# A change to a kernel

A Trainium2 kernel in raw Bass. Each change is traced through the code before it is run; then its result is given, and at the end why.

## The inputs

From the reference program:

~~~python
D_MODEL = 1024
BATCH = 1
SEQ = 256
DEPTH = 2
N_EVEN = (DEPTH + 1) // 2
N_ODD = DEPTH // 2
MIX_WIDTH = D_MODEL
HEAD_DIM = 64
GMLP_GROUPS = 4
GMLP_CHUNK = 128
GMLP_DIM = MIX_WIDTH // 2 // GMLP_GROUPS
GMLP_WIDTH = GMLP_GROUPS * GMLP_DIM
MOBA_HEADS = (MIX_WIDTH // 2) // HEAD_DIM
MOBA_WIDTH = MOBA_HEADS * HEAD_DIM
MOBA_BLOCK = 256
MOBA_TOPK = 3
MOBA_Q_BLOCK = 64
ROPE_THETA = 500000.0
ROPE_DIM = HEAD_DIM // 4
SB_HEADS = MIX_WIDTH // HEAD_DIM
SB_Q_BLOCK = 128
PEER_HEADS = 8
PEER_NKEYS = 128
PEER_NEXPERTS = PEER_NKEYS * PEER_NKEYS
PEER_DKEY = 256
PEER_TOPK = 16
PEER_TOKEN_CHUNK = 128
EVEN_IN = 2 * GMLP_WIDTH + 3 * MOBA_WIDTH
ODD_IN = 3 * SB_HEADS * HEAD_DIM
EPS = 1e-6
kernel_name = "hybrid_gmlp_moba_stickbreak_peer"
_drawn_inputs = setup_inputs
def setup_inputs(seed: int = 0) -> dict:
    key = jax.random.key(seed)
    ks = jax.random.split(key, 20)
    nrm = jax.random.normal
    f32 = jnp.float32
    D = D_MODEL
    return {
        "x": nrm(ks[0], (BATCH, SEQ, D), f32),
        "c": nrm(ks[1], (BATCH, D), f32),
        "w_mod": nrm(ks[2], (DEPTH, D, 6 * D), f32) * (0.5 * D ** -0.5),
        "b_mod": nrm(ks[3], (DEPTH, 6 * D), f32) * 0.02,
        "norm_mix": 1.0 + 0.02 * nrm(ks[4], (DEPTH, D), f32),
        "norm_ffn": 1.0 + 0.02 * nrm(ks[5], (DEPTH, D), f32),
        "even_w_in": nrm(ks[6], (N_EVEN, D, EVEN_IN), f32) * D ** -0.5,
        "gmlp_v_gain": 1.0 + 0.02 * nrm(ks[7], (N_EVEN, GMLP_GROUPS, GMLP_DIM), f32),
        "gmlp_w_s": nrm(ks[8], (N_EVEN, GMLP_GROUPS, GMLP_CHUNK, GMLP_CHUNK), f32) * GMLP_CHUNK ** -0.5,
        "gmlp_b_s": 1.0 + 0.02 * nrm(ks[9], (N_EVEN, GMLP_GROUPS, GMLP_CHUNK), f32),
        "moba_q_gain": 1.0 + 0.02 * nrm(ks[10], (N_EVEN, HEAD_DIM), f32),
        "moba_k_gain": 1.0 + 0.02 * nrm(ks[11], (N_EVEN, HEAD_DIM), f32),
        "even_w_out": nrm(ks[12], (N_EVEN, MIX_WIDTH, D), f32) * MIX_WIDTH ** -0.5,
        "odd_w_in": nrm(ks[13], (N_ODD, D, ODD_IN), f32) * D ** -0.5,
        "odd_w_out": nrm(ks[14], (N_ODD, MIX_WIDTH, D), f32) * MIX_WIDTH ** -0.5,
        "peer_w_q": nrm(ks[15], (DEPTH, D, PEER_HEADS * PEER_DKEY), f32) * D ** -0.5,
        "peer_subkeys": nrm(ks[16], (DEPTH, PEER_HEADS, 2, PEER_NKEYS, PEER_DKEY // 2), f32) * (PEER_DKEY // 2) ** -0.5,
        "peer_u": nrm(ks[17], (DEPTH, PEER_NEXPERTS, D), f32) * D ** -0.5,
        "peer_v": nrm(ks[18], (DEPTH, PEER_NEXPERTS, D), f32),
    }
def setup_inputs(seed=0):
    import zlib
    import numpy as np
    out = dict(_drawn_inputs(seed))
    spreads = {}
    factors = {'gmlp_v_gain': 4.157, 'gmlp_b_s': 3.329, 'moba_q_gain': 5.358, 'moba_k_gain': 5.675}
    for name, (base, spread) in spreads.items():
        noise = np.random.default_rng([zlib.crc32(name.encode()), seed]).standard_normal(out[name].shape)
        drawn = base * np.exp(spread * noise) if base else spread * noise
        out[name] = __import__('jax').numpy.asarray(drawn.astype(out[name].dtype))
    for name, factor in factors.items():
        out[name] = (out[name] * factor).astype(out[name].dtype)
    return out
~~~

## The kernel

This version passes the check below. Parts that the changes do not touch are left out, as marked.

~~~python
from contextlib import ExitStack
import numpy as np
import concourse.bass as bass
from concourse import mybir
D, T, P = 1024, 256, 128
C = D // P
TT = T // P
HEADS, TOPK, NKEYS = 8, 16, 128
SLOTS = HEADS * TOPK
MODC = 6 * C
HALF = NKEYS // 2
GROUP, STEP = 4, 8
STEPS = T // STEP
EVEN_T, ODD_T, OUT_T, WQ_T = 20, 24, 8, 16
GM = 4
LAYERS = 2
ROPE_HALF, HEAD = 8, 64
EPS = 1e-6
NEG = -1e30
RAW = 4
MOD_FIRST, MOD_MIX, MOD_WQ, MOD_ALL = C, 20, 4, LAYERS * MODC // 2
BEFORE_D = MOD_FIRST + MOD_MIX + MOD_WQ
class Count:
    def __init__(self):
        self.n = 0
    def add(self, k=1):
        self.n += k
        return self.n
class Body:
    def __init__(self, eng, sem):
        self.eng, self.sem, self.n = eng, sem, 0
    def seq(self, ins):
        self.n += 1
        ins.then_inc(self.sem, 1)
        self.wait()
    def go(self, ins):
        self.n += 1
        ins.then_inc(self.sem, 1)
    def wait(self, back=0):
        self.eng.wait_ge(self.sem, self.n - back)
    def end(self):
        self.eng.sem_clear(self.sem)
        self.n = 0
class Tile:
    def __init__(self, first, dyn=0):
        self.st, self.dyn = first, dyn
        self.slot, self.pair = first % RAW, first % 2
    def count(self, k=0):
        return self.st + k + self.dyn
    def loaded(self):
        return 16 * (self.st // RAW + 1) + (16 // RAW) * self.dyn
    def has(self, k):
        return self.st >= k or not isinstance(self.dyn, int)
def program(nc, A, O):
    f32, f32r, u32, bf16 = mybir.dt.float32, mybir.dt.float32r, mybir.dt.uint32, mybir.dt.bfloat16
    ALU, ACT, AX = mybir.AluOpType, mybir.ActivationFunctionType, mybir.AxisListType
    ctx = ExitStack()
    with ctx:
        def sb(name, shape, dt=f32):
            return ctx.enter_context(nc.sbuf_tensor(name, shape, dt))
        def sem(name):
            return ctx.enter_context(nc.semaphore(name))
        arena = sb("arena", [P, NKEYS * T])
# ... lines 64 to 73 left out
        iota8 = sb("iota8", [P, NKEYS, STEP], bf16)
        ident, ones, iota = sb("ident", [P, P]), sb("ones", [P, P]), sb("iota", [P, P])
        kept_c = nc.dram_tensor("kept_c", (1, D), f32, kind="Internal").ap()
        modv = sb("modv", [P, LAYERS, MODC])
# ... lines 78 to 82 left out
        gainA = sb("gainA", [P, C])
        small = sb("small", [P, 64])
        def carve(at):
            place = [at]
# ... lines 87 to 117 left out
        assert at_high[0] <= 30720
        subk = carve(30720)[0](2 * HEADS, P)
        AFTER_NORM = NKEYS * T // 2 + 2 * C * T + 2 * T
        scores = carve(AFTER_NORM)[0](HEADS, TT, 2, P)
        qT = carve(AFTER_NORM + 4096)[0](2 * HEADS, T)
        high, at_high = carve(AFTER_NORM + 4096)
        cur, cur2 = high(TT, 2, P), high(TT, 2, P)
        v16, i16 = high(TT, 2, TOPK), high(TT, 2, TOPK, dt=u32)
        cand, cand2 = high(TT, TOPK, TOPK), high(TT, TOPK, TOPK)
        best, pos = high(TT, TOPK), high(TT, TOPK, dt=u32)
        posA, posB = high(TT, TOPK, dt=u32), high(TT, TOPK, dt=u32)
        keys, places = high(TT, 2, TOPK), high(TT, 2, TOPK)
        eq, picked = high(TT, TOPK, TOPK), high(TT, TOPK)
        bestS, keyI, keyJ = high(TT, HEADS, TOPK), high(TT, HEADS, TOPK), high(TT, HEADS, TOPK)
        ssum = high(TT, HEADS)
        rest = high(T)
        assert at_high[0] <= 30720
        ysb = carve(NKEYS * T // 2)[0](TT, D)
        bank = [ctx.enter_context(nc.psum_tensor(f"bank{b}", [P, 512], f32)) for b in range(8)]
        def stream_bank(t):
            return bank[4 + t.slot][:, 0:T]
        def norm_bank(k):
            return bank[0 if k == 2 else 2]
        const_in, mix_in, subk_in = sem("const_in"), sem("mix_in"), sem("subk_in")
# ... lines 142 to 151 left out
        exp_c, c_ready, c_kept, c_back = sem("exp_c"), sem("c_ready"), sem("c_kept"), sem("c_back")
# ... lines 153 to 159 left out
        z_ln, sp_ready, cum_ready = sem("z_ln"), sem("sp_ready"), sem("cum_ready")
        cur_ready, cur_used, picks_ready, keys_done = (sem(n) for n in (
            "cur_ready", "cur_used", "picks_ready", "keys_done"))
        sc_ready, sc_used, best_ready, bexp, gates_ready, routeT = (sem(n) for n in (
            "sc_ready", "sc_used", "best_ready", "bexp", "gates_ready", "routeT"))
# ... lines 165 to 172 left out
                n += tiles
                a += tiles if by == "a" else 0
            base.append(b)
            acts.append(ae)
        SRC = [{"proj": A["even_in"], "out": A["even_out"]}, {"proj": A["odd_in"], "out": A["odd_out"]}]
        MHI = 2 * C + 1
        block = ctx.enter_context(nc.Block())
        @block.sync
        def _(sp):
            def load(t, src):
                if t.has(RAW):
                    sp.wait_ge(lo_done, t.count(1 - RAW))
                sp.dma_start(raw[:, t.slot, :], src).then_inc(raw_in[t.slot], 16)
            def load_all(src, first, count, body=RAW):
                with sp.Fori(0, count // body) as i:
                    for s in range(body):
                        load(Tile(first + s, i * body), src[i * body + s])
            sp.dma_start(cact, A["c"].broadcast_to([P, D])).then_inc(c_in, 16)
            def load_mod(q):
                if q >= 4:
                    sp.wait_ge(mod_used, 2 * (q - 3))
                sp.dma_start(modw[:, q % 4, :, :], A["w_mod"][q]).then_inc(mod_first_in[q % 4], 16)
            for q in range(4):
                load_mod(q)
            for dst, name in ((xT[:, :, :], "xT"), (norms[:, :, :, :], "norms"), (bmod[:, :, :], "bmod"),
                              (ident[:, :], "ident"), (ones[:, :], "ones"), (iota[:, :], "iota")):
                sp.dma_start(dst, A[name]).then_inc(const_in, 16)
            for l in range(LAYERS):
                b = base[l]
                proj, out = SRC[l]["proj"], SRC[l]["out"]
                if l == 0:
                    for q in range(4, MOD_FIRST):
                        load_mod(q)
                for s in range(RAW):
                    load(Tile(b["proj"] + s), proj[s])
                if l:
                    sp.wait_ge(x_ready, 16)
                mix = [(maskKQ, "maskKQ"), (negU, "negU"), (negones, "negones")] if l else [
                    (vg.rearrange("p a b -> p (a b)"), "v_gain"), (bs.rearrange("p a b -> p (a b)"), "b_s"),
                    (wsT, "wsT"), (gmask, "gmask"), (blk64, "blk64"), (rotM, "rotM"), (ropeC, "ropeC"),
                    (ropeS, "ropeS"), (maskQK, "maskQK"), (small[:, 0:2], "qk_gain")]
                for dst, name in mix:
                    src = A[name].broadcast_to([P, GM * P]) if name in ("v_gain", "b_s") else A[name]
                    sp.dma_start(dst, src).then_inc(mix_in, 16)
                sp.dma_start(subk, A["subkeys"][l]).then_inc(subk_in, 16)
                for s in range(RAW, EVEN_T if l == 0 else ODD_T):
                    load(Tile(b["proj"] + s), proj[s])
                load_all(out, b["out"], OUT_T)
                load_all(A["w_q"][l], b["wq"], WQ_T)
                load_all(A["u"][l], b["u"], NKEYS)
                load_all(A["v"][l], b["v"], NKEYS)
            sp.wait_ge(x_ready, 32)
            sp.dma_start(O["y"], xT[:, :, :]).then_inc(out_done, 16)
            sp.wait_ge(out_done, 16)
        MIX0, MIX1 = 16 * 10, 16 * 13
        @block.gpsimd
        def _(pool):
            def load_mod(q, dyn=0):
                pool.wait_ge(mod_used, 2 * (q - 3 + dyn))
                pool.dma_start(modw[:, q % 4, :, :], A["w_mod"][q + dyn]).then_inc(mod_in[q % 4], 16)
            body = Body(pool, pool_own)
            def pick_keys(l):
                shape = [P, TT, TOPK, TOPK]
                row = iota[:, 0:TOPK].unsqueeze(1).unsqueeze(1).broadcast_to(shape)
                with pool.Fori(0, HEADS) as i:
                    pool.wait_ge(picks_ready, HEADS * l + 1 + i)
                    for q, key in enumerate((keyI, keyJ)):
                        body.seq(pool.tensor_tensor(eq, row, places[:, :, q, :].unsqueeze(3).broadcast_to(shape),
                                                    ALU.subtract))
                        body.seq(pool.tensor_scalar(eq, eq, 0.0, None, ALU.is_equal))
                        body.seq(pool.tensor_tensor(eq, eq, keys[:, :, q, :].unsqueeze(2).broadcast_to(shape),
                                                    ALU.mult))
                        n = TOPK // 2
                        while n > 1:
                            body.seq(pool.tensor_tensor(eq[:, :, :, 0:n], eq[:, :, :, 0:n], eq[:, :, :, n:2 * n],
                                                        ALU.add))
                            n //= 2
                        body.seq(pool.tensor_tensor(picked, eq[:, :, :, 0], eq[:, :, :, 1], ALU.add))
                        ins = pool.tensor_copy(key[:, :, bass.ds(i, 1), :].squeeze(2), picked)
                        if q == 0:
                            body.seq(ins)
                        else:
                            ins.then_inc(keys_done, 1)
                    body.end()
            pool.wait_ge(c_ready, 1)
            pool.dma_start(kept_c, cact[0:1, :]).then_inc(c_kept, 16)
            with pool.Fori(0, (MOD_MIX + MOD_WQ) // 4) as i:
                for s in range(4):
                    load_mod(MOD_FIRST + s, 4 * i)
            pick_keys(0)
            pool.wait_ge(tile_done, base[0]["v"] + HALF)
            pool.wait_ge(c_kept, 16)
            pool.dma_start(cact, kept_c.broadcast_to([P, D])).then_inc(c_back, 16)
            with pool.Fori(0, (MOD_ALL - BEFORE_D) // 4) as i:
                for s in range(4):
                    load_mod(BEFORE_D + s, 4 * i)
            pick_keys(1)
        @block.scalar
        def _(act):
            own = Count()
            def hi(t):
                act.wait_ge(raw_in[t.slot], t.loaded())
                if t.has(2):
                    act.wait_ge(tile_done, t.count(-1))
                act.activation(whi[:, t.pair, :], raw[:, t.slot, :], ACT.Copy).then_inc(hi_done, 1)
            def evac(t, out, func=ACT.Copy, scale=1.0):
                act.wait_ge(tile_done, t.count(1))
                src = stream_bank(t)
                if len(out.shape) == 3:
                    src = src.rearrange("p (a b) -> p a b", a=TT)
                act.activation(out, src, func, scale=scale).then_inc(act_evac, 1)
            def square(k, c):
                if k:
                    act.wait_ge(x_ready, 8 * (k - 1) + c + 1)
                act.activation(sq[:, c, :], xT[:, c, :], ACT.Square).then_inc(sq_ready, 1)
            def power(out, src, scale, done):
                act.activation(out, src, ACT.Ln, bias=eps[:, 0:1], scale=scale).then_inc(act_own, 1)
                act.wait_ge(act_own, own.add())
                act.activation(out, out, ACT.Exp, scale=-0.5).then_inc(done, 1)
            def norm(l, w):
                k, sh = 2 * l + w, 3 * C * w
                act.preload_act_table_set("natural_log_exp_and_others")
                act.wait_ge(ss_ready, k + 1)
                power(rs, norm_bank(k)[:, 0:T], 1.0 / D, rs_ready)
                for c in range(C):
                    act.wait_ge(h_ready, 8 * k + c + 1)
                    act.activation(mhi[:, c, :], hf[:, c, :], ACT.Identity,
                                   bias=modv[:, l, sh + c:sh + c + 1]).then_inc(mhi_ready, 1)
            act.preload_act_table_set("natural_log_exp_and_others")
            act.wait_ge(c_in, 16)
            act.activation(junk, cact, ACT.Exp, scale=-1.0).then_inc(act_own, 1)
            act.wait_ge(act_own, own.add())
            act.activation(junk, junk, ACT.Ln, bias=1.0).then_inc(act_own, 1)
            act.wait_ge(act_own, own.add())
            act.activation(junk, junk, ACT.Exp, scale=-1.0).then_inc(exp_c, 1)
            act.wait_ge(const_in, 16 * 6)
            act.wait_ge(eps_ready, 1)
            for c in range(C):
                square(0, c)
            for l in range(LAYERS):
                b = base[l]
                if l:
                    for c in range(C):
                        square(2, c)
                norm(l, 0)
                pj = b["proj"]
                outs = []
                if l == 0:
                    outs += [(gv[:, :, g, :], ACT.Gelu_apprx_tanh, 1.0) for g in range(GM)]
                    outs += [(uT[:, g, :], ACT.Gelu_apprx_tanh, 1.0) for g in range(GM)]
                pairs = 4 if l == 0 else 8
                for p in range(pairs):
                    q_to = qk_raw if l == 0 else qk
                    outs += [(q_to[:, p % 2, 0, :], ACT.Copy, 0.125 if l else 1.0), (q_to[:, p % 2, 1, :], ACT.Copy, 1.0),
                             (vbuf[:, p % 2, :, :], ACT.Copy, 1.0)]
                first = len(outs) - 3 * pairs
                if l:
                    act.preload_act_table_set("natural_log_exp_and_others")
                def step(s):
                    if s < len(outs):
                        hi(Tile(pj + s))
                    if 2 <= s < len(outs) + 2:
                        k = s - 2 - first
                        if k >= 6:
                            act.wait_ge(y_ready, 4 * l + k // 3 - 1)
                        evac(Tile(pj + s - 2), *outs[s - 2])
                for s in range(first + 3):
                    step(s)
                    if l == 0 and s == 6:
                        act.wait_ge(gvar, 1)
                        power(small[:, 16:24], small[:, 8:16], 1.0 / P, gsd)
                for p in range(pairs):
                    s, e = first + 3 * p + 3, 4 * l + p + 1
# ... lines 346 to 386 left out
                def wq(s, dyn, lag=True):
                    hi(Tile(b["wq"] + s, dyn))
                    if lag:
                        evac(Tile(b["wq"] + s - 2, dyn), qT[:, s - 2 + dyn, :])
# ... lines 391 to 395 left out
                for s in range(WQ_T - 2, WQ_T):
                    evac(Tile(b["wq"] + s), qT[:, s, :])
                for h in range(HEADS):
                    act.wait_ge(sc_ready, HEADS * l + h + 1)
                    act.activation(scores[:, h, :, :, :].rearrange("p a b c -> p (a b c)"), bank[h % 4][:, :],
                                   ACT.Copy).then_inc(sc_used, 1)
                def u_step(s, dyn, lag=True):
                    hi(Tile(b["u"] + s, dyn))
                    if lag:
                        evac(Tile(b["u"] + s - 2, dyn), arena[:, bass.ds((s - 2) * T + dyn * T, T)],
                             ACT.Gelu_apprx_tanh)
                def next_head(h):
                    act.wait_ge(cur_used, HEADS * l + h)
                    act.activation(cur, scores[:, bass.ds(h, 1), :, :, :].squeeze(1), ACT.Copy).then_inc(cur_ready, 1)
                act.wait_ge(sc_used, HEADS * (l + 1))
                act.activation(cur, scores[:, 0, :, :, :], ACT.Copy).then_inc(cur_ready, 1)
                for s in range(8):
# ... lines 413 to 440 left out
        def _(dve):
            own = Count()
            def seq(ins):
                ins.then_inc(dve_own, 1)
                dve.wait_ge(dve_own, own.add())
            def lo(t):
                dve.wait_ge(hi_done, t.count(1))
                dve.tensor_tensor(wlo[:, t.pair, :], raw[:, t.slot, :], whi[:, t.pair, :].bitcast(f32),
                                  ALU.subtract).then_inc(lo_done, 1)
            def mod_rows(q, col, dyn=0, rows=(0, 1)):
                if q < MOD_FIRST:
                    dve.wait_ge(mod_first_in[q % 4], 16 * (q // 4 + 1))
                elif rows[0] == 0:
                    dve.wait_ge(mod_in[q % 4], 16 * ((q - MOD_FIRST) // 4 + 1) + 4 * dyn)
                for r in rows:
                    if q or r:
                        dve.wait_ge(mod_used, 2 * (q + dyn) + r)
                    dve.scalar_tensor_tensor(junk, modw[:, q % 4, r, :], 1.0, cact, ALU.mult, ALU.mult,
                                             accum_out=col[:, r:r + 1]).then_inc(mod_used, 1)
            def mod_add(a, b_, src):
                seq(dve.tensor_tensor(modv[:, :, :].rearrange("p a b -> p (a b)")[:, a:b_], src[:, a:b_],
                                      bmod[:, :, :].rearrange("p a b -> p (a b)")[:, a:b_], ALU.add))
            def mod_col(q):
                return modt[:, 2 * q:2 * q + 2]
# ... lines 465 to 479 left out
            dve.wait_ge(const_in, 16 * 6)
            dve.tensor_scalar(eps[:, :], ones[:, 0:1], EPS, None, ALU.mult).then_inc(eps_ready, 1)
            dve.tensor_copy(iota8[:, :, :], iota[:, :].unsqueeze(2).broadcast_to([P, NKEYS, STEP]))
            dve.wait_ge(exp_c, 1)
# ... lines 484 to 489 left out
            for l in range(LAYERS):
# ... lines 491 to 495 left out
                def step(s):
                    if s < (EVEN_T if l == 0 else ODD_T):
                        lo(Tile(pj + s))
                    if mods and s >= 2:
                        q = mods.pop(0)
                        mod_rows(q, mod_col(q))
                if l == 0:
# ... lines 503 to 508 left out
                    seq(dve.tensor_tensor(gsq, gvf, gvf, ALU.mult))
                    dve.tensor_reduce(small[:, 8:16], gsq, AX.X, ALU.add).then_inc(gvar, 1)
                    step(6)
                    step(7)
                    dve.wait_ge(gsd, 1)
                    seq(dve.tensor_tensor(vn.rearrange("p a b c -> p (a b) c"), gvf,
                                          small[:, 16:24].unsqueeze(2).broadcast_to([P, 8, P]), ALU.mult))
                    dve.tensor_tensor(vn, vn, vg.unsqueeze(1).broadcast_to([P, TT, GM, P]),
                                      ALU.mult).then_inc(vn_ready, 1)
# ... lines 518 to 532 left out
                for p in range(pairs):
                    s, e = first + 3 * p + 3, 4 * l + p + 1
                    step(s)
                    if l == 0:
                        step(s + 1)
                        dve.wait_ge(qsd, p + 1)
                        for r in range(2):
                            ins = dve.scalar_tensor_tensor(qn[:, r, :], qk_raw[:, p % 2, r, :], small[:, r:r + 1],
                                                           rstd[:, r, :], ALU.mult, ALU.mult)
                        ins.then_inc(qn_ready, 1)
# ... lines 543 to 549 left out
                        step(s + 2)
                        mx, rsum = small[:, 32:36], small[:, 36:40]
                        SEG = ((0, P), (P, 384))
                        dve.wait_ge(z_ready, e)
# ... lines 554 to 568 left out
                                                        None, ALU.mult)
                        ins.then_inc(p_ready, 1)
                    else:
                        step(s + 1)
                        dve.wait_ge(z_ln, p + 1)
                        for h in range(2):
                            dve.scalar_tensor_tensor(st_[:, h, :], bank[h][:, 0:384], 0.0, pr[:, h, :], ALU.max,
                                                     ALU.add).then_inc(sp_ready, 1)
                        step(s + 2)
                assert not mods
                if l == 0:
                    dve.wait_ge(mod_used, 2 * (MOD_FIRST + MOD_MIX))
                    mod_add(2 * C, MODC, modt)
                dve.wait_ge(mhi_ready, MHI * l + C + 1)
                dve.tensor_tensor(mlo[:, :, :], yT, mhi[:, :, :].bitcast(f32), ALU.subtract).then_inc(m_ready, 1)
                for s in range(OUT_T + 2):
                    if s < OUT_T:
                        lo(Tile(b["out"] + s))
                    if s >= 2:
                        t, c = Tile(b["out"] + s - 2), s - 2
                        dve.wait_ge(tile_done, t.count(1))
                        dve.scalar_tensor_tensor(xT[:, c, :], stream_bank(t), modv[:, l, 2 * C + c:2 * C + c + 1],
                                                 xT[:, c, :], ALU.mult, ALU.add).then_inc(x_ready, 1)
                norm(l, 1)
                if l == 0:
                    for s in range(2 * MOD_WQ):
                        lo(Tile(b["wq"] + s))
                        q = MOD_FIRST + MOD_MIX + s // 2
                        mod_rows(q, mod_col(q), rows=(s % 2,))
                with dve.Fori(2 * MOD_WQ // 4 if l == 0 else 0, WQ_T // 4) as i:
                    for s in range(4):
                        lo(Tile(b["wq"] + s, 4 * i))
                body = Body(dve, dve_body)
                dve.wait_ge(sc_used, HEADS * (l + 1))
                with dve.Fori(0, HEADS) as i:
                    tiles = [Tile(b["u"] + s, 8 * i) for s in range(8)]
                    def lists(op, items, used=None):
                        n = len(items)
                        for k, item in enumerate(items):
                            body.wait(n - 1 if n <= body.n else 0)
                            ins = op(*item)
                            ins.then_inc(used, 1) if used is not None and k == n - 1 else body.go(ins)
                    def top8(c1, c2, top, idx):
                        return dve.max(top[:, 0:8], c1)
                    def drop8(c1, c2, top, idx):
                        return dve.match_replace(c2, top[:, 0:8], c1, -3e38)
                    def place8(c1, c2, top, idx):
                        return dve.max_index(idx[:, 0:8], top[:, 0:8], c1)
                    def next8(c1, c2, top, idx):
                        return dve.max(top[:, 8:16], c2)
                    def place16(c1, c2, top, idx):
                        return dve.max_index(idx[:, 8:16], top[:, 8:16], c2)
                    four = [(cur[:, a, q, :], cur2[:, a, q, :], v16[:, a, q, :], i16[:, a, q, :])
                            for a in range(TT) for q in range(2)]
                    two = [(cand[:, a, :, :].rearrange("p a b -> p (a b)"),
                            cand2[:, a, :, :].rearrange("p a b -> p (a b)"), best[:, a, :], pos[:, a, :])
                           for a in range(TT)]
                    dve.wait_ge(cur_ready, HEADS * l + 1 + i)
                    lo(tiles[0])
                    for item in four:
                        body.go(top8(*item))
                    lo(tiles[1])
                    lists(drop8, four)
                    lo(tiles[2])
                    for item in four:
                        ins = place8(*item)
                    ins.then_inc(cur_used, 1)
                    lo(tiles[3])
                    lists(next8, four)
                    lo(tiles[4])
                    lists(place16, four)
                    body.wait()
                    body.seq(dve.tensor_tensor(cand, v16[:, :, 0, :].unsqueeze(3).broadcast_to([P, TT, TOPK, TOPK]),
                                               v16[:, :, 1, :].unsqueeze(2).broadcast_to([P, TT, TOPK, TOPK]),
                                               ALU.add))
                    lo(tiles[5])
                    for item in two:
                        body.go(top8(*item))
                    lists(drop8, two)
                    lo(tiles[6])
                    for item in two:
                        place8(*item)
                    lists(next8, two)
                    lo(tiles[7])
                    lists(place16, two)
                    dve.wait_ge(keys_done, HEADS * l + i)
                    dve.tensor_copy(keys, i16)
                    body.wait()
                    body.go(dve.tensor_scalar(posA, pos, 4, None, ALU.logical_shift_right))
                    body.go(dve.tensor_scalar(posB, pos, TOPK - 1, None, ALU.bitwise_and))
                    body.go(dve.tensor_copy(bestS[:, :, bass.ds(i, 1), :].squeeze(2), best))
                    body.wait(1)
                    dve.tensor_copy(places[:, :, 0, :], posA)
                    dve.tensor_copy(places[:, :, 1, :], posB).then_inc(picks_ready, 1)
                    body.wait()
                    body.end()
                bshape = [P, TT, HEADS, TOPK]
                seq(dve.tensor_copy(ssum, bestS[:, :, :, 0]))
                dve.tensor_tensor(bestS, bestS, ssum.unsqueeze(3).broadcast_to(bshape),
                                  ALU.subtract).then_inc(best_ready, 1)
                dve.wait_ge(bexp, l + 1)
                seq(dve.tensor_reduce(ssum, bestS, AX.X, ALU.add))
                seq(dve.reciprocal(ssum, ssum))
                dve.tensor_tensor(bestS, bestS, ssum.unsqueeze(3).broadcast_to(bshape),
                                  ALU.mult).then_inc(gates_ready, 1)
                dve.wait_ge(routeT, l + 1)
                seq(dve.tensor_copy(slotI[:, 0:T], bank[2][:, 0:T]))
                dve.tensor_copy(slotI[:, T:T + STEP], slotI[:, 0:STEP])
                dve.tensor_copy(route[:, 0, :], bank[2][:, T:2 * T])
                seq(dve.tensor_copy(route[:, 1, :], bank[3][:, 0:T]))
                seq(dve.tensor_tensor(rest, bank[3][:, 0:T], route[:, 1, :], ALU.subtract))
                seq(dve.tensor_copy(route[:, 2, :], rest))
                seq(dve.tensor_tensor(rest, rest, route[:, 2, :], ALU.subtract))
                seq(dve.tensor_copy(route[:, 3, :], rest))
                def first_keys(k, dyn=0):
                    if k >= 2 or not isinstance(dyn, int):
                        dve.wait_ge(w_done, 128 * l + 2 * (k - 1) + 2 * dyn)
                    t0 = STEP * (k if k <= STEPS else k - STEPS) + STEP * dyn
                    shape = [P, NKEYS, STEP]
                    dve.tensor_tensor(oneI[:, k % 2, :, :], iota8[:, :, :],
                                      slotI[:, bass.ds(t0, STEP)].unsqueeze(1).broadcast_to(shape),
                                      ALU.is_equal).then_inc(oneI_done, 1)
                def second_keys(k, dyn, half):
                    n = STEPS * (2 * l + half) + k
                    if n or not isinstance(dyn, int):
                        dve.wait_ge(gJ_done, 3 * n + 3 * dyn)
                    shape = [P, HALF, STEP]
                    row = route[:, 0, bass.ds(STEP * k + STEP * dyn, STEP)].unsqueeze(1).broadcast_to(shape)
                    body.go(dve.tensor_tensor(isJ[:, :, :], iota8[:, HALF * half:HALF * (half + 1), :], row,
                                              ALU.is_equal))
                def gated(k, dyn, half):
                    n = STEPS * (2 * l + half) + k
                    body.wait()
                    if n >= 2 or not isinstance(dyn, int):
                        dve.wait_ge(w_done, 2 * (n - 1) + 2 * dyn)
                    for part in range(3):
                        g = route[:, 1 + part, bass.ds(STEP * k + STEP * dyn, STEP)]
                        dve.tensor_tensor(gJ[:, k % 2, part, :, :], isJ[:, :, :],
                                          g.unsqueeze(1).broadcast_to([P, HALF, STEP]), ALU.mult).then_inc(gJ_done, 1)
                def weigh(g, dyn, half):
                    total = l * 128 + 64 * half + g
                    dve.wait_ge(w_done, total + 1 + dyn)
                    t0 = g * GROUP + GROUP * dyn
                    part = arena[:, HALF * T * half:HALF * T * (half + 1)].rearrange("p (j t) -> p t j", t=T)
                    part = part[:, bass.ds(t0, GROUP), :]
                    w = bank[total % 2][:, 0:GROUP * HALF].rearrange("p (t j) -> p t j", t=GROUP)
                    dve.tensor_tensor(part, w, part, ALU.mult).then_inc(w_used, 1)
                def body_b(i, first):
                    for s in range(4):
                        if s % 2 == 0:
                            second_keys(s // 2, 2 * i, 0)
                        else:
                            first_keys((s + 1) // 2, 2 * i)
                        lo(Tile(b["u"] + HALF + s, 4 * i))
                        if s % 2 == 0:
                            gated(s // 2, 2 * i, 0)
                        if first and s == 1:
                            dve.wait_ge(act_evac, acts[l]["u"] + HALF)
                        if not (first and s == 0):
                            weigh(s - 1, 4 * i, 0)
                    body.end()
                first_keys(0)
                body_b(0, True)
                with dve.Fori(1, 16) as i:
                    body_b(i, False)
                def g_lo(t, j):
                    dve.wait_ge(ghi_done, j + 1)
                    dve.tensor_tensor(glo[:, t.pair, :], arena[:, bass.ds((j - 128 * l) * T, T)],
                                      ghi[:, t.pair, :].bitcast(f32), ALU.subtract).then_inc(glo_done, 1)
                def body_c(i, first):
                    for s in range(4):
# ... lines 740 to 759 left out
                def body_d(dyn, between=lambda s: None):
                    for s in range(16):
                        t = Tile(b["v"] + HALF + s, dyn)
                        g_lo(t, 128 * l + HALF + s + dyn)
                        lo(t)
                        between(s)
# ... lines 766 to 785 left out
        def _(pe):
# ... lines 787 to 809 left out
            def sum_square(k, c):
                pe.wait_ge(sq_ready, 8 * k + max(c + 1, 2))
                ins = pe.matmul(norm_bank(k)[:, 0:T], ones[:, :], sq[:, c, :], start=c == 0, stop=c == C - 1)
                if c == C - 1:
                    ins.then_inc(ss_ready, 1)
            pe.wait_ge(const_in, 16 * 6)
            for l in range(LAYERS):
# ... lines 817 to 826 left out
                def step(s):
                    if s >= tiles:
                        return
                    if s >= 4:
                        pe.wait_ge(act_evac, ae + s - 3)
                    weights(Tile(pj + s), swap=(l == 0 and s < GM) or (s >= first and (s - first) % 3 == 2))
# ... lines 833 to 865 left out
                            pe.wait_ge(ya_ready, 1)
                        else:
                            pe.wait_ge(a_ready, 2 * p)
                        for h, hd in enumerate(heads):
                            z = bank[h]
                            pe.matmul(z[:, 0:P], q[hd, 0:P], k[hd, 0:P], start=True, stop=False,
                                      skip_group_check=True)
                            pe.matmul(z[:, 0:P], ident[:, :], maskQK, start=False, stop=False,
                                      skip_group_check=True)
                            pe.matmul(z[:, P:384], q[hd, P:T], k[hd, :], start=False, stop=False,
                                      skip_group_check=True)
                            ins = pe.matmul(z[:, T:384], ident[:, :], maskQK, start=False, stop=True,
                                            skip_group_check=True)
                        ins.then_inc(z_ready, 1)
                        step(s + 2)
                        pe.wait_ge(p_ready, p + 1)
                        for h in range(2):
                            for r in range(3):
                                ins = pe.transpose(bank[h][:, r * P:(r + 1) * P], pr[:, h, r * P:(r + 1) * P],
                                                   ident[:, :])
                            ins.then_inc(pT_ready, 1)
                    else:
                        pe.wait_ge(act_evac, ae + s - 1)
                        pe.wait_ge(a_ready, 2 * (e - 1))
                        for h, hd in enumerate(heads):
                            z = bank[h]
                            pe.matmul(z[:, 0:T], k[hd, 0:P], q[hd, :], start=True, stop=False,
                                      skip_group_check=True)
                            pe.matmul(z[:, 0:P], ident[:, :], maskKQ, start=False, stop=False,
                                      skip_group_check=True)
                            pe.matmul(z[:, T:384], k[hd, P:T], q[hd, P:T], start=False, stop=False,
                                      skip_group_check=True)
                            ins = pe.matmul(z[:, T:384], ident[:, :], maskKQ, start=False, stop=True,
                                            skip_group_check=True)
                        ins.then_inc(z_ready, 1)
                        step(s + 1)
                        for h in range(2):
                            z, sp_ = bank[h], st_[:, h, :]
                            pe.wait_ge(sp_ready, 2 * p + h + 1)
                            pe.matmul(z[:, 0:T], negU, sp_[:, 0:T], start=False, stop=False, skip_group_check=True)
                            pe.matmul(z[:, P:T], negones, sp_[:, T:384], start=False, stop=False,
                                      skip_group_check=True)
                            pe.matmul(z[:, T:384], negU, sp_[:, T:384], start=False, stop=True,
                                      skip_group_check=True).then_inc(cum_ready, 1)
                        step(s + 2)
                    pe.wait_ge(y_ready, e - 1) if e > 1 else None
                    for h, hd in enumerate(heads):
                        pe.wait_ge(a_ready, 2 * (e - 1) + h + 1)
                        yo = bank[2]
                        pe.matmul(yo[hd, 0:T], v[:, 0, hd], aT[:, h, 0:T], start=True, stop=False,
                                  skip_group_check=True)
                        ins = pe.matmul(yo[hd, P:T], v[:, 1, hd], aT[:, h, T:384], start=False, stop=True,
                                        skip_group_check=True)
                    ins.then_inc(yp_ready, 1)
                pe.wait_ge(m_ready, 5 * l + 3)
                for s in range(OUT_T):
                    if s >= 4:
                        pe.wait_ge(x_ready, 16 * l + s - 3)
                    weights(Tile(b["out"] + s))
                    if s >= 6:
                        sum_square(2 * l + 1, 2 * (s - 6))
                        sum_square(2 * l + 1, 2 * (s - 6) + 1)
                for c in range(4, C):
                    sum_square(2 * l + 1, c)
                pe.wait_ge(m_ready, 5 * l + 5)
                def ring(name, s, dyn):
                    pe.wait_ge(act_evac, acts[l][name] + s - 3 + dyn)
                    weights(Tile(b[name] + s, dyn))
                with pe.Fori(0, WQ_T // 4) as i:
                    for s in range(4):
                        ring("wq", s, 4 * i)
                pe.wait_ge(act_evac, acts[l]["u"])
                pe.wait_ge(subk_in, 16 * (l + 1))
                for h in range(HEADS):
                    if h >= 4:
                        pe.wait_ge(sc_used, HEADS * l + h - 3)
                    for a in range(TT):
                        for q in range(2):
                            r = (2 * a + q) * P
                            ins = pe.matmul(bank[h % 4][:, r:r + P], qT[:, 2 * h + q, a * P:(a + 1) * P],
                                            subk[:, 2 * h + q, :], start=True, stop=True)
                    ins.then_inc(sc_ready, 1)
                with pe.Fori(0, HALF // 4) as i:
                    for s in range(4):
                        ring("u", s, 4 * i)
                pe.wait_ge(keys_done, HEADS * (l + 1))
                for a in range(TT):
                    for src, at in ((keyI, 0), (keyJ, T)):
                        pe.transpose(bank[2][:, at + a * P:at + (a + 1) * P],
                                     src[:, a, :, :].rearrange("p a b -> p (a b)"), ident[:, :])
                pe.wait_ge(gates_ready, l + 1)
                for a in range(TT):
                    ins = pe.transpose(bank[3][:, a * P:(a + 1) * P], bestS[:, a, :, :].rearrange("p a b -> p (a b)"),
                                       ident[:, :])
                ins.then_inc(routeT, 1)
                def onehot_product(g, dyn, half, half_dyn=0):
                    total = l * 128 + 64 * half + g
                    if g % 2 == 0:
                        k = STEPS * half + g // 2
                        pe.wait_ge(oneI_done, (2 * STEPS + 1) * l + k + 1 + half_dyn)
                        pe.wait_ge(gJ_done, 3 * (2 * STEPS * l + k + 1) + 3 * half_dyn)
                    if total >= 2 or not isinstance(dyn, int):
                        pe.wait_ge(w_used, total - 1 + dyn)
                    two = (g // 2) % 2
                    for k in range(GROUP):
                        out, at = bank[total % 2][:, HALF * k:HALF * (k + 1)], GROUP * (g % 2) + k
                        for part in range(3):
                            ins = pe.matmul(out, oneI[:, two, :, at], gJ[:, two, part, :, at],
                                            start=part == 0, stop=part == 2)
                    ins.then_inc(w_done, 1)
                def body_b(i):
                    for s in range(4):
                        ring("u", HALF + s, 4 * i)
                        onehot_product(s, 4 * i, 0, 2 * i)
                body_b(0)
                with pe.Fori(1, 16) as i:
                    body_b(i)
                def v_tile(s, dyn, start=False, stop=False):
                    t = Tile(b["v"] + s, dyn)
                    vs = [slice(512 * h, 512 * h + 512) for h in range(2)]
                    ts_ = [slice(a * P, (a + 1) * P) for a in range(TT)]
                    pe.wait_ge(hi_done, t.count(1))
                    pe.wait_ge(ghi_done, 128 * l + s + 1 + dyn)
                    for a in range(TT):
                        for h in range(2):
                            pe.matmul(bank[4 + 2 * a + h][:, :], ghi[:, t.pair, ts_[a]], whi[:, t.pair, vs[h]],
                                      start=start, stop=False, skip_group_check=True)
                    pe.wait_ge(glo_done, 128 * l + s + 1 + dyn)
                    for a in range(TT):
                        for h in range(2):
                            pe.matmul(bank[4 + 2 * a + h][:, :], glo[:, t.pair, ts_[a]], whi[:, t.pair, vs[h]],
                                      start=False, stop=False, skip_group_check=True)
                    pe.wait_ge(lo_done, t.count(1))
                    for a in range(TT):
                        for h in range(2):
                            ins = pe.matmul(bank[4 + 2 * a + h][:, :], ghi[:, t.pair, ts_[a]],
                                            wlo[:, t.pair, vs[h]], start=False, stop=stop, skip_group_check=True)
                    return ins.then_inc(tile_done, 1)
                def body_c(i, start):
                    for s in range(4):
                        v_tile(s, 4 * i, start and s == 0)
                        onehot_product(s, 4 * i, 1, 2 * i)
                pe.wait_ge(act_evac, acts[l]["u"] + NKEYS)
                body_c(0, True)
                with pe.Fori(1, 16) as i:
                    body_c(i, False)
                with pe.Fori(16, 31) as i:
                    for s in range(4):
                        v_tile(s, 4 * i)
                for s in range(4):
                    ins = v_tile(NKEYS - 4 + s, 0, False, s == 3)
                for c in range(C):
                    for a in range(TT):
                        if c == 0:
                            pe.wait_ge(y_copied, 4 * l + 2 * a + 1)
                            pe.wait_ge(w_used, 128 * (l + 1))
                        if c == 4:
                            pe.wait_ge(y_copied, 4 * l + 2 * a + 2)
                        at = T * (c % 2) + a * P
                        ins = pe.transpose(bank[c // 2][:, at:at + P], ysb[:, a, c * P:(c + 1) * P], ident[:, :])
                    if c % 2:
                        ins.then_inc(yT_ready, 1)
def constants():
    f = np.float32
    r = np.arange(P)
    q = r % HEAD
    ident = np.eye(P, dtype=f)
    inv = (500000.0 ** (-np.arange(ROPE_HALF, dtype=f) / ROPE_HALF)).astype(f)
    ang = np.arange(T, dtype=f)[None, :] * inv[q % ROPE_HALF][:, None]
    roped = (q < 2 * ROPE_HALF)[:, None]
    rot = np.zeros((P, P), f)
# ... lines 1037 to 1041 left out
    return {
        "ident": ident, "ones": np.ones((P, P), f), "iota": np.tile(r.astype(f), (P, 1)),
        "blk64": (r[:, None] // HEAD == r[None, :] // HEAD).astype(f), "rotM": rot,
        "ropeC": np.where(roped, np.cos(ang), 1).astype(f), "ropeS": np.where(roped, np.sin(ang), 0).astype(f),
        "negU": -(r[:, None] >= r[None, :]).astype(f), "negones": -np.ones((P, P), f),
        "maskKQ": np.where(r[:, None] >= r[None, :], NEG, 0).astype(f),
        "maskQK": np.where(r[None, :] > r[:, None], NEG, 0).astype(f),
        "gmask": (r[:, None] <= r[None, :]).astype(f),
    }
def kernel(**inputs):
# ... lines 1052 to 1055 left out
    def tiles(w):
        return pack(w.reshape(C, P, -1, P).transpose(2, 1, 0, 3)).reshape(-1, P, D)
    def by_pair(w, starts, width):
        return [w[:, s + P * p:s + P * (p + 1)] for p in range(width // P) for s in starts]
# ... lines 1060 to 1064 left out
    data = {
# ... lines 1066 to 1071 left out
        "w_q": np.stack([tiles(w) for w in x["peer_w_q"]]),
        "subkeys": pack(x["peer_subkeys"].transpose(0, 4, 1, 2, 3)).reshape(LAYERS, P, 2 * HEADS, P),
        "u": np.stack([pack(u.reshape(P, P, C, P).transpose(1, 3, 2, 0)).reshape(NKEYS, P, D)
                       for u in x["peer_u"]]),
# ... lines 1076 to 1081 left out
    A = {n: nc.dram_tensor(f"in_{n}", a.shape, mybir.dt.float32, kind="ExternalInput").ap() for n, a in data.items()}
    O = {"y": nc.dram_tensor("out_y", (P, C, T), mybir.dt.float32, kind="ExternalOutput").ap()}
# ... lines 1084 to 1088 left out
~~~

## The check

Each version is built for the chip and then run in the instruction-level simulator with its race detector on. The run must end, and the outputs must be finite and agree with the reference within bounds. A version can fail by a data race, a semaphore race, a deadlock, NaN or inf, wrong values, a read of memory that it has not written, or a refusal by the build. The simulator fills memory that was never written with NaN and refuses most reads of bytes that still belong to an earlier tile. The race detector takes semaphore waits and drains, with what follows from them, as order. Queue order serves between TensorE's matmuls and transposes, except in the row-tile case below; on another engine it does not order a compute instruction's write after an earlier compute instruction's read, whatever the distance. It also counts as data races, when nothing orders them, two engines on one PSUM bank and 32-partition quadrant, reads included; two matmuls from different row tiles of one tiling mode into one bank and quadrant; and two Pool instructions in which different Q7 cores both read or both write the same 16 partitions, the cores being counted from each operand's start partition. A wait on an engine's compute instruction covers its earlier compute instructions. Most reads of SBUF or PSUM bytes last written under another tensor's name are refused, padding included.

## Change 1, to the kernel above

~~~diff
--- before.py
+++ after.py
@@ -255,6 +255,7 @@
                             ins.then_inc(keys_done, 1)
                     body.end()
             pool.wait_ge(c_ready, 1)
+            pool.tensor_copy(picked.rearrange("p a b -> p (a b)"), ones[:, 0:TT * TOPK]).then_inc(keys_done, 1)
             pool.dma_start(kept_c, cact[0:1, :]).then_inc(c_kept, 16)
             with pool.Fori(0, (MOD_MIX + MOD_WQ) // 4) as i:
                 for s in range(4):
@@ -651,7 +652,7 @@
                     lists(next8, two)
                     lo(tiles[7])
                     lists(place16, two)
-                    dve.wait_ge(keys_done, HEADS * l + i)
+                    dve.wait_ge(keys_done, HEADS * l + 1 + i)
                     dve.tensor_copy(keys, i16)
                     body.wait()
                     body.go(dve.tensor_scalar(posA, pos, 4, None, ALU.logical_shift_right))
@@ -948,7 +949,7 @@
                 with pe.Fori(0, HALF // 4) as i:
                     for s in range(4):
                         ring("u", s, 4 * i)
-                pe.wait_ge(keys_done, HEADS * (l + 1))
+                pe.wait_ge(keys_done, HEADS * (l + 1) + 1)
                 for a in range(TT):
                     for src, at in ((keyI, 0), (keyJ, T)):
                         pe.transpose(bank[2][:, at + a * P:at + (a + 1) * P],
~~~

### Trace

1. The diff, hunk by hunk.
 - Pool: after `pool.wait_ge(c_ready, 1)`, a new `tensor_copy` reads `ones[:, 0:32]`, writes `picked` and adds 1 to `keys_done`.
 - DVE: before `dve.tensor_copy(keys, i16)`, the wait on `keys_done` goes from 8l+i to 8l+1+i.
 - PE: before the key transposes, the wait goes from 8(l+1) to 8(l+1)+1.

2. Is the new operand legal? `picked` is `high(TT, TOPK)`, f32 in SBUF. Flattened it is 32 elements per partition, and `ones[:, 0:32]` has the same shape. Neither side is PSUM, so Pool may run it.

3. Is `ones` loaded when Pool reads it? Pool waits only for `c_ready`, whose increment is not printed. DVE executes `dve.wait_ge(const_in, 16 * 6)` before `dve.wait_ge(exp_c, 1)`. The SiLU value of `cact` that `kept_c` saves needs the `exp_c` result, so `c_ready` plausibly follows both waits. Nothing printed overwrites `ones`. The read appears covered, subject to the omitted lines 484-489.

4. Do the counts balance? The copy makes `keys_done` 1, and each head adds 1.
 - l=0, i=0: DVE waits for 1, met by the copy. Head 0 then gives 2.
 - i=4: DVE waits for 5, which is 1 plus heads 0 to 3.
 - i=7: the wait is 8, which is 1 plus seven heads. PE then waits for 9, all eight heads.
 - l=1: DVE waits for 9 up to 16, and PE for 17, the total 1+16.
 Every trip keeps its old meaning. The copy precedes all of `pick_keys` and waits only for `c_ready`, so no cycle appears. All increments come from Pool, each wait needing the whole prefix. The semaphore use balances.

5. Which bytes does `picked` occupy? In f32 words, AFTER_NORM = 16384 + 4096 + 512 = 20992, and `high` begins at 25088. Before `picked` come `cur` and `cur2` (1024), `v16` and `i16` (128), `cand` and `cand2` (1024), `best` and `pos` (64), `posA` and `posB` (64), `keys` and `places` (128), and `eq` (512). Their sum is 2944, so `picked` is words 28032 to 28063 of `arena`. This takes `carve` to be a running offset, as its `place = [at]` and the asserts suggest.

6. Who else uses those words between `c_ready` and the first head? `qT = carve(AFTER_NORM + 4096)[0](2 * HEADS, T)` starts at the same 25088. Word offset 2944 lies in row 11 (2816 to 3071). ACT writes that row in `evac(Tile(b["wq"] + s - 2, dyn), qT[:, s - 2 + dyn, :])`, and PE reads it for head 5's scores. Formerly Pool's first write to `picked` came after `picks_ready`, long after those reads. The new write comes in the first microseconds, before row 11. Mix-phase buffers may share the words too; their carving is left out.

7. Does anything order the copy before ACT's write of `qT` row 11? The copy signals only `keys_done`. Its printed waiters are DVE inside the heads loop and PE after half of u. The heads loop is entered after `sc_used` reaches 8, so after all of `qT` has been written and read. ACT's path to row 11 is `raw_in`, `tile_done`, `act_evac`: no `keys_done`.

8. Could Pool's DMAs carry the order instead? `load_mod(MOD_FIRST + s, ...)` is issued after the copy and raises `mod_in`. DVE waits for it in `mod_rows`, and that work feeds the modulation used before wq. This path would need a DMA's completion to prove the earlier copy finished. The DMA increment says its own data landed. The Trainium skill's GPSIMD page says consecutive Pool instructions are no barrier between Q7 cores, and completion gates only what waits on that instruction's semaphore. Its PSUM page adds that the sequencer waits for earlier instructions to be dispatched, not completed. The eight cores may therefore still owe the copy's write when `mod_in` rises. `c_kept` has the same limit, and Pool itself waits for it only much later.

9. Would the values survive? By time, the copy should end long before row 11 is written, so a plain run would likely give right numbers. The detector asks for order by semaphore, and two writes by Pool and ACT to words 28032-28063 have none in the printed lines. Later Pool writes to `picked` are ordered: `picks_ready` follows DVE's wait for at least 1.

10. Weighing: the counts are consistent and no deadlock or refusal shows. The fault is the early write into arena space shared with `qT` row 11, and possibly with mix buffers sooner. It holds on every schedule as a missing order. What could save it is an omitted wait, or the detector treating a Pool DMA as covering earlier Pool work. A data race is forecast.

Verdict before the run: it fails with a data race (chance of passing: 13 in 100).

### Result

The version failed with a data race.

~~~text
RaceCondition: Single-core race (core 0)
WRITE(arena) without proper synchronization with prior op WRITE(arena) which is Pool instruction #5, but this WRITE is only synchronized with Pool instructions through #4. The current op is SDMA packets on HWDGE queue of SP (qSPDynamicHW) engines 0,1,2,3,4,5,6,7,8,9,10,11,12,13,14,15 (#25 on engine 0).
Prior Instruction I-577 :  PL TensorCopy wait:S[c_ready]>=1 out=[dt.float32@arena_set+28032:[[32768, 128], [1, 32]]] in=[dt.float32@ones_set:[[128, 128], [1, 32]]]  update:S[keys_done]++1
Current Instruction I-81 :  SP DMACopy out=[dt.float32@arena_set+27904:[[32768, 128], [1, 256]]] in=[dt.float32@in_ropeC_set:[[256, 128], [1, 256]]] queue=qSPDynamicHW mode=Copy oob_is_err=True cce_op=AluOpType.bypass single_packet=False ant_dge_precooked=True  update:S[mix_in]+=16
~~~

## Trying a fix

Step 6 found this fault: Pool #5, `I-577`, is the early copy into `picked`, +28032, and `I-81` is SP's `ropeC` load over +27904 to +28159, the mix buffer on `qT` row 11. The copy must come after that row's last readers; `sc_used` at 8 marks that.

~~~diff
--- before.py
+++ after.py
@@ -256,9 +256,10 @@
                     body.end()
             pool.wait_ge(c_ready, 1)
-            pool.tensor_copy(picked.rearrange("p a b -> p (a b)"), ones[:, 0:TT * TOPK]).then_inc(keys_done, 1)
             pool.dma_start(kept_c, cact[0:1, :]).then_inc(c_kept, 16)
             with pool.Fori(0, (MOD_MIX + MOD_WQ) // 4) as i:
                 for s in range(4):
                     load_mod(MOD_FIRST + s, 4 * i)
+            pool.wait_ge(sc_used, HEADS)
+            pool.tensor_copy(picked.rearrange("p a b -> p (a b)"), ones[:, 0:TT * TOPK]).then_inc(keys_done, 1)
             pick_keys(0)
             pool.wait_ge(tile_done, base[0]["v"] + HALF)
~~~

`sc_used` reaches 8 only after PE's score matmuls have read all of `qT`, whose row 11 ACT wrote over `ropeC`. All loads in Pool's first loop are issued before the new wait, and ACT's eight copies need no head, so no cycle appears. The counts stay 1 plus heads, and `picks_ready` orders the next write to `picked`. The remaining risk is an unprinted user of those words. Chance of passing: 92 in 100.

The patched version passed the check.

The run confirms that the new place of the copy passes with the shifted `keys_done` counts; the patched version was not run on a chip. The patch cures the fault and gives up only the early copy. "The copy must come after that row's last readers" is too strict: for the reported pair, a wait by SP for `keys_done` at 1 before the `ropeC` load would also give the order, and a target outside the arena would also do. The wait by SP was not run. That `ropeC`'s readers precede `qT` row 11 rests on left-out lines.

## Why change 1 failed

Every new write by a compute instruction to a shared arena needs an order, by waits or drains and what follows from them, against each earlier tenant of its bytes, loads by DMA included. The copy's sole increment goes to `keys_done`, on which SP never waits. In the passing kernel the first write to `picked` came after `pool.wait_ge(picks_ready, HEADS * l + 1 + i)`, long after the mix phase.

On a chip nothing printed orders the two writes either. If the copy landed last, it would put ones over part of `ropeC`; whether the timing allows that is not run. That unordered accesses to one memory are a real hazard is stated by the Trainium skill's architecture page.

The trace in hindsight. Steps 5 to 7 decided it: the word range of step 5 was exact, and step 7 saw that nothing before the heads waits on `keys_done`. The trace led with ACT's write of `qT` row 11 as the partner; the pair met first is SP's `ropeC` load, which steps 6 and 10 allowed for only as "mix buffers", their carving being left out. Step 7's "after all of `qT` has been written and read" holds, and the patched version builds on it. Its run bears out the counts of step 4. Step 3 rested on the omitted lines around `c_ready`; the patched version reads `ones` only after `sc_used`, which follows ACT's own wait on `const_in`. Step 8's doubt over `mod_in` remains open.

To carry over. When an added instruction writes a buffer carved from a shared arena earlier than its first former use, check that all uses of each earlier tenant of those bytes, DMA loads included, are ordered before the new write or after it. Where one is not, add a wait that orders it, move the write behind a wait that covers the last of those uses, or write other bytes.
